# A change to a kernel

A Trainium2 kernel in raw Bass. Each change is traced through the code before it is run; then its result is given, and at the end why.

## The inputs

From the reference program:

~~~python
D_MODEL = 1024
BATCH = 1
SEQ = 512
DEPTH = 1
N_MIXERS = 2
EPS = 1e-6
DSW_PATTERNS = ((128, 1), (512, 4), (2048, 16))
DSW_GROUPS = len(DSW_PATTERNS)
DSW_HEADS = 16
DSW_HEAD_DIM = D_MODEL // DSW_HEADS
DSW_IN_DIM = 3 * DSW_GROUPS * DSW_HEADS * DSW_HEAD_DIM
GLA_HEADS = 4
GLA_DK = D_MODEL // 2
GLA_DV = D_MODEL
GLA_HK = GLA_DK // GLA_HEADS
GLA_HV = GLA_DV // GLA_HEADS
GLA_GATE_RANK = 16
GLA_TAU = 16.0
GLA_CHUNK = 64
GLA_SPLITS = (GLA_DK, 2 * GLA_DK, 2 * GLA_DK + GLA_DV, 2 * GLA_DK + GLA_DV + GLA_GATE_RANK)
GLA_IN_DIM = 2 * GLA_DK + 2 * GLA_DV + GLA_GATE_RANK
FFN_DIM = 2816
CONV_WIDTH = 3
N_ATTN_LAYERS = (DEPTH + 1) // N_MIXERS
N_GLA_LAYERS = DEPTH // N_MIXERS
kernel_name = "hybrid_dilated_attn_gla_convffn_adaln"
_drawn_inputs = setup_inputs
def setup_inputs(seed: int = 0) -> dict:
    key = jax.random.key(seed)
    ks = jax.random.split(key, 20)
    D, F = D_MODEL, FFN_DIM
    def nrm(k, shape, scale):
        return jax.random.normal(k, shape, jnp.float32) * scale
    return {
        "x": nrm(ks[0], (BATCH, SEQ, D), 1.0),
        "c": nrm(ks[1], (BATCH, D), 1.0),
        "w_ada": nrm(ks[2], (DEPTH, D, 6 * D), 0.5 * D ** -0.5),
        "b_ada": nrm(ks[3], (DEPTH, 6 * D), 0.01),
        "norm_mix": 1.0 + nrm(ks[4], (DEPTH, D), 0.01),
        "norm_ffn": 1.0 + nrm(ks[5], (DEPTH, D), 0.01),
        "attn_w_in": nrm(ks[6], (N_ATTN_LAYERS, D, DSW_IN_DIM), D ** -0.5),
        "attn_w_out": nrm(ks[7], (N_ATTN_LAYERS, D, D), D ** -0.5),
        "gla_w_in": nrm(ks[8], (N_GLA_LAYERS, D, GLA_IN_DIM), D ** -0.5),
        "gla_w_gate": nrm(ks[9], (N_GLA_LAYERS, GLA_GATE_RANK, GLA_DK), GLA_GATE_RANK ** -0.5),
        "gla_b_gate": nrm(ks[10], (N_GLA_LAYERS, GLA_DK), 0.01),
        "gla_norm": 1.0 + nrm(ks[11], (N_GLA_LAYERS, GLA_HV), 0.01),
        "gla_w_out": nrm(ks[12], (N_GLA_LAYERS, GLA_DV, D), GLA_DV ** -0.5),
        "ffn_w_up": nrm(ks[13], (DEPTH, D, 2 * F), D ** -0.5),
        "ffn_conv_w": nrm(ks[14], (DEPTH, CONV_WIDTH, F), CONV_WIDTH ** -0.5),
        "ffn_conv_b": nrm(ks[15], (DEPTH, F), 0.01),
        "ffn_w_down": nrm(ks[16], (DEPTH, F, D), F ** -0.5),
        "norm_final": 1.0 + nrm(ks[17], (D,), 0.01),
    }
def setup_inputs(seed=0):
    import zlib
    import numpy as np
    out = dict(_drawn_inputs(seed))
    spreads = {}
    factors = {'b_ada': 6.331, 'norm_mix': 8.0, 'norm_ffn': 8.0, 'ffn_conv_b': 8.0, 'norm_final': 5.746}
    for name, (base, spread) in spreads.items():
        noise = np.random.default_rng([zlib.crc32(name.encode()), seed]).standard_normal(out[name].shape)
        drawn = base * np.exp(spread * noise) if base else spread * noise
        out[name] = __import__('jax').numpy.asarray(drawn.astype(out[name].dtype))
    for name, factor in factors.items():
        out[name] = (out[name] * factor).astype(out[name].dtype)
    return out
~~~

## The kernel

This version passes the check below. Parts that the changes do not touch are left out, as marked.

~~~python
from contextlib import ExitStack
import concourse.bass as bass
from concourse import mybir
F32 = mybir.dt.float32
F32R = mybir.dt.float32r
ACT = mybir.ActivationFunctionType
ALU = mybir.AluOpType
AX = mybir.AxisListType
P = 128
T = 512
D = 1024
KT = D // P
NT = T // P
# ... lines 14 to 18 left out
HALF = T // 2
QUAD = 32
EPS = 1e-6
SCORE_SCALE = float(E) ** -0.5
MASKED = -3.0e38
ROOT_STEPS = 6
# ... lines 25 to 32 left out
MOD = 6 * KT
MIDDLE = (2, 6)
MOD1 = 2 * KT
ADA1 = ((0, 2), (2, 4), (4, 6), (6, 8))
# ... lines 37 to 49 left out
def decoder_layer(nc, x, c, w_ada, b_ada, norm_mix, norm_ffn, attn_w_in, attn_w_out,
# ... lines 51 to 60 left out
    with ctx:
        def tensor(scope, name, shape, dt=F32):
            return scope.enter_context(nc.sbuf_tensor(name, shape, dt))
        def sem(name):
            return ctx.enter_context(nc.semaphore(name))
        xT = tensor(ctx, "xT", [P, KT, T])
# ... lines 67 to 71 left out
        mask = tensor(ctx, "mask", [P, 2, HALF])
# ... lines 73 to 75 left out
        mod = tensor(ctx, "mod", [P, MOD])
        gain = tensor(ctx, "gain", [P, 2, KT])
# ... lines 78 to 91 left out
        probs = tensor(scope_a, "probs", [P, 2, 2, NT, HALF])
# ... lines 93 to 98 left out
        hh = tensor(scope_a, "hh", [P, KT, T], F32R)
        hl = tensor(scope_a, "hl", [P, KT, T], F32R)
        scope_a.close()
        scope_s = ExitStack()
        ada1 = tensor(scope_s, "ada1", [P, 2, KT, D // 2])
        acc1 = tensor(scope_s, "acc1", [P, MOD1 * P])
        x_nat = tensor(scope_s, "x_nat", [P, NT, D])
        xr_nat = tensor(scope_s, "xr_nat", [P, NT, D])
        xr = tensor(scope_s, "xr", [P, KT, T])
# ... lines 108 to 120 stand in the diff
        act_h = tensor(scope_f, "act_h", [P, FT, T], F32R)
        act_l = tensor(scope_f, "act_l", [P, FT, T], F32R)
        gate_in = tensor(scope_f, "gate_in", [P, T])
        gate = tensor(scope_f, "gate", [P, T])
        scope_f.close()
        scope_g = ExitStack()
        tensor(scope_g, "below_act_h", [P, (2 + 1 + 1 + 2 + 2 * KT) * T])
        wh_first = tensor(scope_g, "wh_first", [P, 2, KT, P], F32R)
        wl_first = tensor(scope_g, "wl_first", [P, 2, KT, P], F32R)
        scope_g.close()
        scope_e = ExitStack()
        out_n = tensor(scope_e, "out_n", [P, NT, D])
        nfin = tensor(scope_e, "nfin", [P, D])
        scope_e.close()
        banks = [ctx.enter_context(nc.psum_tensor(f"bank{i}", [P, T], F32)) for i in range(8)]
        proj, score, turn, o_acc = banks[0:2], banks[2:4], banks[4:6], banks[6:8]
# ... lines 137 to 143 stand in the diff
        cond_step, mod_step = sem("cond_step"), sem("mod_step")
        acc1_step, weighted, pool_acc1_step = sem("acc1_step"), sem("weighted"), sem("pool_acc1_step")
        start_turned = sem("start_turned")
        start_taken = sem("start_taken")
# ... lines 148 to 153 stand in the diff
        hh_done, hl_done = sem("hh_done"), sem("hl_done")
        mod1_done, mod1_taken = sem("mod1_done"), sem("mod1_taken")
        same_done = sem("same_done")
        h_ready, l_ready = sem("h_ready"), sem("l_ready")
        strip_done, strip_taken = sem("strip_done"), sem("strip_taken")
        tail_done = sem("tail_done")
        acc_step = sem("acc_step")
        y_done = sem("y_done")
        turned = [sem("turned0"), sem("turned1")]
        turn_taken = [sem("turn_taken0"), sem("turn_taken1")]
        scored, masked, nmax_done, exp_done = sem("scored"), sem("masked"), sem("nmax_done"), sem("exp_done")
        swapped, mix_dve, mix_act = sem("swapped"), sem("mix_dve"), sem("mix_act")
        scaled, pv_done = sem("scaled"), sem("pv_done")
        oa_copied, o_summed, oh_done, ol_done = sem("oa_copied"), sem("o_summed"), sem("oh_done"), sem("ol_done")
        x1_done = sem("x1_done")
        scores_seen, strip_seen = sem("scores_seen"), sem("strip_seen")
        fraw_in = [sem(f"fraw_in{i}") for i in range(FRAW)]
        fh_ready, fl_ready, fstrip_done = sem("fh_ready"), sem("fl_ready"), sem("fstrip_done")
        tap2_done, tap1_done, tap0_done = sem("tap2_done"), sem("tap1_done"), sem("tap0_done")
        gate_done, gated, act_h_done, act_l_done = sem("gate_done"), sem("gated"), sem("act_h_done"), sem("act_l_done")
        x2_done, nat_done, ssq_done, rstd_step, out_done, root_o_done, stored = (
            sem("x2_done"), sem("nat_done"), sem("ssq_done"), sem("rstd_step"), sem("out_done"),
            sem("root_o_done"), sem("stored"))
        gained, out_a_done = sem("gained"), sem("out_a_done")
# ... lines 178 to 192 left out
        out_banks = banks[0:OUT_AHEAD]
        fill_steps = [(o, t) for o in range(OUT_AHEAD) for t in range(KT - 1)]
        X1_STEPS = ([(o, slice(0, T)) for o in range(OUT_AHEAD)] +
                    [(o, slice(HALF * hf, HALF * (hf + 1))) for hf in range(2) for o in range(OUT_AHEAD, OUT_STRIPS)])
        def start_bank(c):
            return banks[(5, 6, 7, 4)[c]]
        BACK_AT = {4: (0,), 5: (1,), 6: (2, 3), 7: (4, 5, 6, 7)}
        def out_part(t, m):
            return t[:, m % 4, T * (m // 4):T * (m // 4 + 1)]
        def y_bank(o):
            return banks[(o + 4) % 8]
        def is_first(n):
            return isinstance(n, int) and n == 0
        def is_last(n):
            return isinstance(n, int) and n == PAIRS - 1
        def qkv_bank(n, par, s):
            return banks[2] if is_first(n) and s == 2 else proj[(par + s) % 2]
# ... lines 210 to 213 left out
                return None
            if is_first(n) and h < 8:
                return h // 2 + 3 if h < 6 else None
            return h // 2 + 2
# ... lines 218 to 224 stand in the diff
            return slice(at, at + n) if isinstance(at, int) else bass.ds(at, n)
        def bodies(eng, body):
            body(0, 0, True, False)
            with eng.Fori(0, (PAIRS - 2) // 2) as m:
# ... lines 229 to 232 left out
        def p_blocks(j):
            tiles = (2 * (j % 2), 2 * (j % 2) + 1)
            return [(b, part) for b in tiles for part in range(2) if not (j == 0 and b == 0 and part == 0)]
        def tile_of(t, f):
            at = slice(f, f + 1) if isinstance(f, int) else bass.ds(f, 1)
# ... lines 238 to 276 left out
        def _(sp):
            sp.dma_start(cond[:, 0, :], c_cols).then_inc(c_in, 16)
            for i in range(NT):
                sp.dma_start(x_nat[:, i, :], x_rows[i]).then_inc(x_in[i], 16)
            ada1_src = ada[:, :, 0:MOD1 * P].rearrange("p t (g n) -> p t g n", g=2)
            def load_ada1(c):
# ... lines 283 to 293 stand in the diff
            load_ada1(0)
            load_first(0)
            load_first(1)
            load_ada1(1)
# ... lines 298 to 300 left out
            def load_strips(n, first):
                for s in range(RING if first else 0, STRIPS):
                    kind, g = strip_of(s)
                    at = {"q": 0, "k": 1, "v": 2}[kind] * GROUPS * D + g * D
                    src = w_qkv[:, :, columns(sp, at + P * n, P)]
                    ada_loads = (4, 7) if first else (2, 5)
                    if s in ada_loads:
                        half = ada_loads.index(s)
                        src_ada = ada[:, half * KT // 2:(half + 1) * KT // 2, columns(sp, MOD1 * P + T * n, T)]
                    sp.wait_ge(h_ready, STRIPS * n + s - RING + 1)
                    sp.wait_ge(l_ready, STRIPS * n + s - RING + 1)
                    if at == 0:
                        sp.sem_inc(strip_seen, 1)
                    sp.dma_start(raw[:, s % RING], src).then_inc(raw_in[s % RING], 16)
                    if s in ada_loads:
                        if not (first and half == 0):
                            sp.wait_ge(acc_step, KT * n + 4 * half)
                        elif first:
                            sp.wait_ge(hl_done, KT)
                        sp.dma_start(ada_raw[:], src_ada).then_inc(ada_in, 16)
            load_strips(0, True)
            with sp.Fori(1, PAIRS) as n:
                load_strips(n, False)
            for o in range(OUT_STRIPS):
                g = QKV_STRIPS + o
                sp.wait_ge(h_ready, g - RING + 1)
                sp.wait_ge(l_ready, g - RING + 1)
                sp.dma_start(raw[:, g % RING], w_o[:, :, P * o:P * (o + 1)]).then_inc(raw_in[g % RING], 16)
            def up_columns(f, u):
                return w_up[:, :, columns(sp, FF * u + P * f, P)]
            for j in range(FRAW):
                sp.wait_ge(h_ready, QKV_STRIPS + OUT_STRIPS - 1 + j)
                sp.wait_ge(l_ready, QKV_STRIPS + OUT_STRIPS - 1 + j)
                sp.dma_start(raw[:, j], up_columns(0, j)).then_inc(fraw_in[j], 16)
            with sp.Fori(1, FT) as f:
                for u in range(2):
                    src = up_columns(f, u)
                    sp.wait_ge(fh_ready, 2 * f + u - FRAW + 1)
                    sp.wait_ge(fl_ready, 2 * f + u - FRAW + 1)
                    sp.dma_start(raw[:, u], src).then_inc(fraw_in[u], 16)
            with sp.Fori(0, FT // 2) as m:
                for u in range(2):
                    j = UP_STRIPS + 2 * m + u
                    src = w_down[columns(sp, 2 * m + u, 1)].rearrange("a p n -> p (a n)")
                    sp.wait_ge(fh_ready, j - FRAW + 1)
                    sp.wait_ge(fl_ready, j - FRAW + 1)
                    sp.dma_start(raw[:, u].rearrange("p t n -> p (t n)"), src).then_inc(fraw_in[u], 16)
            sp.wait_ge(act_l_done, FT)
            sp.wait_ge(fstrip_done, UP_STRIPS)
            sp.dma_start(nfin[:], norm_final.partition_broadcast(P)).then_inc(nfin_in, 16)
            for i in range(NT):
                for m, done in ((i, out_a_done), (i + NT, out_done)):
                    sp.wait_ge(done, i + 1)
                    sp.dma_start(out_rows[i][:, T * (m // 4):T * (m // 4 + 1)], out_part(out_n, m)).then_inc(stored, 16)
            sp.wait_ge(stored, 16 * 2 * NT)
        @block.gpsimd
        def _(pool):
            nc.gpsimd.memset(ident[:], 0.0).then_inc(const_done, 1)
            nc.gpsimd.memset(ones[:], 1.0).then_inc(const_done, 1)
            nc.gpsimd.memset(mask[:], 0.0).then_inc(const_done, 1)
            nc.gpsimd.memset(same[:], 0.0).then_inc(const_done, 1)
            pool.wait_ge(const_done, 4)
            nc.gpsimd.affine_select(out=ident[:], in_=ident[:], compare_op=ALU.not_equal, fill=1.0, base=0,
                                    pattern=[[-1, P]], channel_multiplier=1).then_inc(const_done, 1)
            view = same[:].rearrange("p (a i) -> p a i", i=4)
            nc.gpsimd.affine_select(out=view, in_=view, compare_op=ALU.not_equal, fill=1.0, base=0,
                                    pattern=[[0, P // 4], [-1, 4]], channel_multiplier=1).then_inc(const_done, 1)
            pool.wait_ge(const_done, 6)
            for r in range(4):
                if r:
                    pool.wait_ge(const_done, 6 + 2 * r)
                part = mask[QUAD * r:QUAD * (r + 1), 0]
                nc.gpsimd.affine_select(out=part[:, 0:P], in_=part[:, 0:P], compare_op=ALU.is_ge, fill=MASKED,
                                        base=-r, pattern=[[1, P]], channel_multiplier=-4).then_inc(const_done, 1)
                nc.gpsimd.affine_select(out=part[:, P:HALF], in_=part[:, P:HALF], compare_op=ALU.is_ge, fill=MASKED,
                                        base=r, pattern=[[-1, P]], channel_multiplier=4).then_inc(const_done, 1)
            pool.wait_ge(const_done, 14)
            for g in range(2):
                part = mask[:, 1, P * g:P * (g + 1)]
                nc.gpsimd.affine_select(out=part, in_=part, compare_op=ALU.is_ge, fill=MASKED,
                                        base=0, pattern=[[-1, P]], channel_multiplier=1).then_inc(const_done, 1)
            pool.wait_ge(norm_step, ROOT_STEPS)
            for i in (2, 3):
                nc.gpsimd.tensor_scalar(xr_nat[:, i], x_nat[:, i], root[:, ROOT_STEPS, i:i + 1], 0.0, ALU.mult, ALU.add
                                        ).then_inc(pool_xr_done, 1)
            part = acc1[:, 2 * P * ADA1[1][0]:2 * P * ADA1[1][1]]
            for t in range(1, KT):
                pool.wait_ge(weighted, t + 1)
                if t >= 2:
                    pool.wait_ge(pool_acc1_step, t - 1)
                nc.gpsimd.tensor_tensor(part, ada1_slice(1, 0) if t == 1 else part, ada1_slice(1, t), ALU.add
                                        ).then_inc(pool_acc1_step, 1)
            for t in range(*MIDDLE):
# ... lines 394 to 404 stand in the diff
            for i in range(NT):
                pe.wait_ge(x_in[i], 16)
            for t in range(KT):
                if t >= 4:
                    pe.wait_ge(start_taken, t - 3)
                for i in range(NT):
                    last = nc.tensor.transpose(banks[t % 4][:, P * i:P * (i + 1)], x_nat[:, i, P * t:P * (t + 1)], ident[:])
                last.then_inc(start_turned, 1)
            pe.wait_ge(rows_in, 5 * 16)
            nc.tensor.transpose(banks[4][:, 0:ROWS_A], rows_a[:], ident[0:ROWS_A, 0:ROWS_A])
            nc.tensor.transpose(banks[4][:, P:P + ROWS_B], rows_b[:], ident[0:ROWS_B, 0:ROWS_B]).then_inc(start_turned, 1)
            nc.tensor.matmul(banks[7][:, 0:P], same[:], same[:], start=True, stop=True).then_inc(same_done, 1)
            pe.wait_ge(xr_done, 2)
            pe.wait_ge(pool_xr_done, 2)
            for t in range(KT):
                pe.wait_ge(start_taken, KT + 2 + t - 3 if t >= 4 else KT - 3 + t)
                for i in range(NT):
                    last = nc.tensor.transpose(banks[t % 4][:, P * i:P * (i + 1)], xr_nat[:, i, P * t:P * (t + 1)], ident[:])
                last.then_inc(start_turned, 1)
            def start_modulation(c):
                lo, hi = ADA1[c]
                if c == 1:
                    pe.wait_ge(pool_acc1_step, KT - 1)
                else:
                    pe.wait_ge(acc1_step, KT * max(c, 1))
                for i in range(2 * (hi - lo)):
                    at = P * (2 * lo + i)
                    last = nc.tensor.transpose(start_bank(c)[:, P * i:P * (i + 1)], acc1[:, at:at + P],
                                               ident[:])
                last.then_inc(mod1_done, 1)
            def start_strips(tiles):
                for s, t in [(s, t) for t in tiles for s in range(RING)]:
                    if t == 0:
                        pe.wait_ge(l_ready, s + 1)
                    if s == 0:
                        pe.wait_ge(hl_done, t + 1)
                    bank = qkv_bank(0, 0, s)
                    if t == 0:
                        pe.wait_ge(start_taken, 2 * KT + 2)
                    nc.tensor.matmul(bank[:], wl[:, s, t], hh[:, t], start=(t == 0), stop=False)
                    nc.tensor.matmul(bank[:], wh[:, s, t], hh[:, t], start=False, stop=False)
# ... lines 446 to 454 stand in the diff
                    nc.tensor.matmul(bank[:], wh[:, slot, t], xh[:, t], start=False, stop=False)
                    last = nc.tensor.matmul(bank[:], wh[:, slot, t], xl[:, t], start=False, stop=(t == KT - 1))
                return last
            def make_scores(n, par, d):
# ... lines 459 to 461 left out
                side, tiles = d // 2, (2 * (d % 2), 2 * (d % 2) + 1)
                for b in tiles:
                    at = HALF * (b % 2)
                    if side == 0:
                        lo = P * max(b - 1, 0)
                        for hd in range(2):
                            e = slice(E * hd, E * (hd + 1))
                            last = nc.tensor.matmul(score[hd][:, at + (P if b == 0 else 0):at + HALF],
# ... lines 470 to 529 left out
            def sum_squares(hf):
                pe.wait_ge(sq_added, OUT_STRIPS - 1 + (OUT_STRIPS - OUT_AHEAD) * hf)
# ... lines 532 to 535 left out
            def spread_root(hf):
                pe.wait_ge(diag_done, 2 * (hf + 1))
# ... lines 538 to 584 left out
            for hf in range(2):
                tokens = slice(HALF * hf, HALF * (hf + 1))
                for o in range(OUT_AHEAD, OUT_STRIPS):
                    if hf == 0:
                        pe.wait_ge(l_ready, QKV_STRIPS + o + 1)
                    pe.wait_ge(x1_done, o - OUT_AHEAD + 1 if hf == 0 else o + 1)
                    out_tiles(o, range(KT), tokens).then_inc(tail_done, 1)
                    if hf == 1 and o == OUT_AHEAD:
                        sum_squares(0)
                    if hf == 1 and o == OUT_STRIPS - 2:
                        spread_root(0)
            pe.wait_ge(fl_ready, 2)
            for hf in range(2):
                tokens = slice(HALF * hf, HALF * (hf + 1))
                for t in range(KT):
                    if hf == 0 and t == 3:
# ... lines 601 to 607 stand in the diff
                        last = nc.tensor.matmul(banks[j][:, tokens], wh_first[:, j, t], fl[:, t, tokens],
                                                start=False, stop=(t == KT - 1))
                        if hf == 1 and t == KT - 1:
                            last.then_inc(fstrip_done, 1)
            def up(i):
                for w in range(2):
                    for u in range(2):
# ... lines 615 to 621 left out
                        bank, slot = banks[2 * w + u], 2 * w + u
# ... lines 623 to 666 left out
        def _(act):
# ... lines 668 to 673 left out
            nc.scalar.activation(cond[:, 1], cond[:, 0], ACT.Exp, scale=-1.0).then_inc(cond_step, 1)
# ... lines 675 to 678 left out
            act.wait_ge(const_done, 4)
# ... lines 680 to 684 left out
            for t in range(KT):
                act.wait_ge(start_turned, t + 1)
                nc.scalar.activation(xT[:, t], banks[t % 4][:], ACT.Copy).then_inc(start_taken, 1)
            act.wait_ge(start_turned, KT + 1)
            nc.scalar.activation(cols_a[:], banks[4][:, 0:ROWS_A], ACT.Copy).then_inc(start_taken, 1)
            nc.scalar.activation(cols_b[:], banks[4][:, P:P + ROWS_B], ACT.Copy).then_inc(start_taken, 1)
            for t in range(KT):
                act.wait_ge(start_turned, KT + 2 + t)
                nc.scalar.activation(xr[:, t], banks[t % 4][:], ACT.Copy).then_inc(start_taken, 1)
# ... lines 694 to 704 left out
            def weigh_ada1(t):
                act.wait_ge(ada1_in[4 + t // 2], 32)
                for k in (t, t + 1):
                    nc.scalar.activation(ada1_slice(1, k), ada1_slice(1, k), ACT.Copy, scale=cond[:, 4, k:k + 1]
                                         ).then_inc(weighted, 1)
            def start_high(c):
                act.wait_ge(mod_step, 2 * (c + 1))
                for t in range(*ADA1[c]):
                    nc.scalar.activation(hh[:, t], xr[:, t], ACT.Identity, bias=mod[:, t:t + 1],
                                         scale=gain[:, 0, t:t + 1]).then_inc(hh_done, 1)
                    if t in range(*MIDDLE):
                        act.wait_ge(hl_done, t - 1)
                        nc.scalar.activation(xn[:, t % 2], xr[:, t], ACT.Identity, bias=mod[:, t:t + 1],
                                             scale=gain[:, 0, t:t + 1]).then_inc(xn_done, 1)
# ... lines 719 to 728 stand in the diff
                act.wait_ge(turned[1], turns_before(n) + use + 1)
                nc.scalar.activation(dst, turn[1][:], ACT.Copy).then_inc(turn_taken[1], 1)
            def body(n, par, project, attend):
                before = 2 if project else 0
                for h in range(HALVES):
# ... lines 734 to 749 left out
                    if attend:
                        if h in SCORE_AT:
# ... lines 752 to 754 left out
                            for b in (2 * (d % 2), 2 * (d % 2) + 1):
                                for hd in range(2):
                                    tile = probs[:, hd, side, b, (P if d == 0 and b == 0 else 0):HALF]
                                    last = nc.scalar.activation(tile, tile, ACT.Exp, bias=nmax[:, side, b, hd:hd + 1],
                                                                scale=SCORE_SCALE, accum_out=stat[:, side, b, 1, hd:hd + 1])
                            last.then_inc(exp_done, 1)
                        if h == 8:
                            act.wait_ge(mix_dve, MIX_STEPS * (n - 1) + 3)
                            nc.scalar.activation(mix[:, 3:5], mix[:, 1:3], ACT.Exp, scale=SCORE_SCALE).then_inc(mix_act, 1)
# ... lines 764 to 778 left out
            def square(e):
                o, tokens = X1_STEPS[e]
                act.wait_ge(x1_done, e + 1)
                if e >= 3:
                    act.wait_ge(sq_added, e - 2)
                nc.scalar.activation(sq2[:, e % 2, tokens] if e else sq_sum[:], xT[:, o, tokens], ACT.Square
# ... lines 785 to 796 stand in the diff
            for e in range(4, 8):
                square(e)
                if e == 5:
# ... lines 800 to 824 left out
            def up(i):
                for w in range(2):
                    f = 2 * i + w
                    for u in range(2):
# ... lines 829 to 832 left out
                        if u == 1:
                            act.wait_ge(fstrip_done, j)
                            nc.scalar.activation(gate_in[:], banks[2 * w][:], ACT.Identity, bias=tap(3, f),
                                                 scale=tap(2, f)).then_inc(tap2_done, 1)
# ... lines 837 to 854 left out
            for i in range(NT):
                act.wait_ge(gained, NT)
                act.wait_ge(rstd_step, 3 * (i // 2) + 3)
                nc.scalar.activation(out_part(out_n, i), out_part(out_n, i), ACT.Copy,
                                     scale=root[:, ROOT_STEPS, 2 * NT + i:2 * NT + i + 1]).then_inc(out_a_done, 1)
        @block.vector
        def _(dve):
            dve.wait_ge(cond_step, 1)
            nc.vector.tensor_scalar(cond[:, 2], cond[:, 1], 1.0, None, ALU.add).then_inc(cond_step, 1)
# ... lines 864 to 866 left out
            nc.vector.tensor_tensor(cond[:, 4], cond[:, 0], cond[:, 3], ALU.mult).then_inc(cond_step, 1)
            dve.wait_ge(cond_step, 4)
            def accumulate(c):
                lo, hi = ADA1[c]
# ... lines 871 to 877 stand in the diff
                    else:
                        dve.wait_ge(acc1_step, KT * max(c - 1, 0) + t)
                        nc.vector.scalar_tensor_tensor(part, ada1_slice(c, t), cond[:, 4, t:t + 1], part,
                                                       ALU.mult, ALU.add).then_inc(acc1_step, 1)
            def add_square(e):
                tokens = X1_STEPS[e][1]
# ... lines 884 to 886 left out
                nc.vector.tensor_tensor(sq_sum[:, tokens], sq_sum[:, tokens], sq2[:, e % 2, tokens], ALU.add
                                        ).then_inc(sq_added, 1)
            def inverse_root(q, sums, lo, hi):
                v, y, r = root[:, 1, lo:hi], root[:, 3, lo:hi], root[:, ROOT_STEPS, lo:hi]
                nc.vector.tensor_scalar(v, sums, 1.0 / D, EPS, ALU.mult, ALU.add).then_inc(norm_step, 1)
# ... lines 892 to 894 left out
                nc.vector.tensor_tensor(root[:, 4, lo:hi], y, y, ALU.mult).then_inc(norm_step, 1)
                dve.wait_ge(norm_step, ROOT_STEPS * q + 3)
                nc.vector.tensor_tensor(root[:, 5, lo:hi], root[:, 4, lo:hi], v, ALU.mult).then_inc(norm_step, 1)
                dve.wait_ge(norm_step, ROOT_STEPS * q + 4)
                nc.vector.tensor_scalar(root[:, 0, lo:hi], root[:, 5, lo:hi], -0.5, 1.5, ALU.mult, ALU.add
                                        ).then_inc(norm_step, 1)
                dve.wait_ge(norm_step, ROOT_STEPS * q + 5)
                nc.vector.tensor_tensor(r, y, root[:, 0, lo:hi], ALU.mult).then_inc(norm_step, 1)
                dve.wait_ge(norm_step, ROOT_STEPS * (q + 1))
            dve.wait_ge(row_squares, NT)
            inverse_root(0, root[:, 0, 0:NT], 0, NT)
# ... lines 906 to 918 stand in the diff
            def split_qkv(n, s):
                split_l(h_ready, STRIPS * n + s + 1, raw[:, s % RING], wh[:, qkv_slot(n, s)],
                        wl[:, qkv_slot(n, s)], l_ready)
            dve.sem_inc(masked, 1)
            dve.sem_inc(o_summed, 1)
            def start_gains(c):
                lo, hi = ADA1[c]
                dve.wait_ge(mod1_done, c + 1)
                nc.vector.tensor_reduce(of_tiles(mod_raw, lo, hi),
                                        start_bank(c)[:].rearrange("p (g t n) -> p g t n", g=2, n=P), AX.X, ALU.add
# ... lines 929 to 931 left out
                nc.vector.tensor_tensor(of_tiles(mod, lo, hi), of_tiles(mod_raw, lo, hi), of_tiles(cols_a, lo, hi), ALU.add
                                        ).then_inc(mod_step, 1)
                dve.wait_ge(mod_step, 2 * c + 1)
                nc.vector.scalar_tensor_tensor(gain[:, 0, lo:hi], mod[:, KT + lo:KT + hi], 1.0,
                                               cols_a[:, MOD + lo:MOD + hi], ALU.add, ALU.mult).then_inc(mod_step, 1)
                dve.wait_ge(mod_step, 2 * (c + 1))
            def start_tiles(c):
                for t in range(*ADA1[c]):
                    dve.wait_ge(start_taken, KT + 2 + t + 1)
                    if t >= 2:
                        dve.wait_ge(hl_done, t - 1)
                    nc.vector.tensor_scalar(xn[:, t % 2], xr[:, t], gain[:, 0, t:t + 1], mod[:, t:t + 1],
                                            ALU.mult, ALU.add).then_inc(xn_done, 1)
                    dve.wait_ge(xn_done, t + 1)
                    dve.wait_ge(hh_done, t + 1)
                    nc.vector.tensor_tensor(hl[:, t], xn[:, t % 2], hh[:, t].bitcast(F32), ALU.subtract
                                            ).then_inc(hl_done, 1)
            accumulate(0)
            split_qkv(0, 0)
# ... lines 951 to 956 stand in the diff
            start_gains(2)
            accumulate(3)
            start_gains(3)
# ... lines 960 to 963 left out
            def mask_scores(n, d):
# ... lines 965 to 967 left out
                for b in (2 * (d % 2), 2 * (d % 2) + 1):
                    lo = P if d == 0 and b == 0 else 0
                    for hd in range(2):
                        last = nc.vector.tensor_tensor_reduce(
                            probs[:, hd, side, b, lo:HALF], score[hd][:, HALF * (b % 2) + lo:HALF * (b % 2 + 1)],
# ... lines 973 to 976 left out
                nc.vector.tensor_scalar(nmax[:, side, b:b + 2], stat[:, side, b:b + 2, 0], -SCORE_SCALE, None,
                                        ALU.mult).then_inc(nmax_done, 1)
# ... lines 979 to 986 left out
            def body(n, par, project, attend):
                before = 2 if project else 0
                for h in range(HALVES):
# ... lines 990 to 1014 left out
                    if attend:
                        if h in SCORE_AT:
                            mask_scores(n, SCORE_AT[h])
                        if h == 8:
# ... lines 1019 to 1028 left out
                            nc.vector.tensor_tensor(mix[:, 1], stat[:, :, :, 0], mix[:, 0], ALU.subtract).then_inc(mix_dve, 1)
                            nc.vector.tensor_tensor(mix[:, 2], swap[:, ::-1, :, 0], mix[:, 0],
                                                    ALU.subtract).then_inc(mix_dve, 1)
                        if h == 9:
                            dve.wait_ge(mix_act, n)
                            nc.vector.tensor_tensor(mix[:, 5], stat[:, :, :, 1], mix[:, 3], ALU.mult).then_inc(mix_dve, 1)
                            nc.vector.tensor_tensor(mix[:, 6], swap[:, ::-1, :, 1], mix[:, 4], ALU.mult).then_inc(mix_dve, 1)
                            dve.wait_ge(mix_dve, MIX_STEPS * (n - 1) + 5)
                            nc.vector.tensor_tensor(mix[:, 7], mix[:, 5], mix[:, 6], ALU.add).then_inc(mix_dve, 1)
# ... lines 1038 to 1040 left out
                            nc.vector.tensor_tensor(mix[:, 5], mix[:, 3], mix[:, 8], ALU.mult).then_inc(mix_dve, 1)
# ... lines 1042 to 1052 left out
                if attend:
                    dve.wait_ge(oa_copied, n)
                    nat = "p (b j r) -> p b j r"
                    nc.vector.tensor_tensor(o_sum[:].rearrange(nat, b=NT, r=4), o_a[:].rearrange(nat, b=NT, r=4),
                                            o_acc[1][:].rearrange("p (r b j) -> p b j r", b=NT, r=4),
                                            ALU.add).then_inc(o_summed, 1)
                    dve.wait_ge(oh_done, n)
                    at = bass.ds(n - 1, 1)
                    nc.vector.tensor_tensor(ol[:, at].rearrange("p a n -> p (a n)"), o_sum[:],
                                            oh[:, at].rearrange("p a n -> p (a n)").bitcast(F32),
                                            ALU.subtract).then_inc(ol_done, 1)
# ... lines 1064 to 1067 left out
            dve.wait_ge(mod_step, 2 * len(ADA1) + 1)
            nc.vector.scalar_tensor_tensor(gain[:, 1], mod[:, 4 * KT:5 * KT], 1.0, cols_a[:, MOD + KT:MOD + 2 * KT],
                                           ALU.add, ALU.mult).then_inc(mod_step, 1)
            dve.wait_ge(mod_step, 2 * len(ADA1) + 2)
            def add_attention(e):
                o, tokens = X1_STEPS[e]
# ... lines 1074 to 1077 left out
                nc.vector.scalar_tensor_tensor(xT[:, o, tokens], out_banks[o % 4][:, tokens],
                                               mod[:, 2 * KT + o:2 * KT + o + 1], xT[:, o, tokens],
                                               ALU.mult, ALU.add).then_inc(x1_done, 1)
                if e not in (0, 1, 8):
                    add_square(e - 1)
            def second_root(hf):
                lo = NT + 2 * hf
                dve.wait_ge(sq_summed, hf + 1)
                inverse_root(1 + hf, squares[:, 2 * hf:2 * hf + 2], lo, lo + 2)
                for i in (2 * hf, 2 * hf + 1):
                    nc.vector.tensor_scalar(diag[:, P * i:P * (i + 1)], ident[:], root[:, ROOT_STEPS, NT + i:NT + i + 1],
                                            None, ALU.mult).then_inc(diag_done, 1)
            def second_norm(hf, t):
# ... lines 1091 to 1100 stand in the diff
            for e in range(4, 8):
                add_attention(e)
                if e == 5:
                    split_first(split_l, 0, fl_ready, wl)
# ... lines 1105 to 1123 left out
            def gate_branch(f, w):
                dve.wait_ge(gate_done, f + 1)
                dve.wait_ge(fstrip_done, 2 * f + 2)
                nc.vector.tensor_tensor(gate[:], gate[:], banks[2 * w + 1][:], ALU.mult).then_inc(gated, 1)
                dve.wait_ge(act_h_done, f + 1)
                nc.vector.tensor_tensor(tile_of(act_l, f), gate[:], tile_of(act_h, f).bitcast(F32),
                                        ALU.subtract).then_inc(act_l_done, 1)
            def up(i):
                for w in range(2):
                    f = 2 * i + w
                    for u in range(2):
# ... lines 1135 to 1137 left out
                        if u == 1:
                            for back, done, before in ((1, tap1_done, tap2_done), (2, tap0_done, tap1_done)):
                                dve.wait_ge(before, f + 1)
                                nc.vector.scalar_tensor_tensor(gate_in[:, back:T], banks[2 * w][:, 0:T - back],
                                                               tap(2 - back, f), gate_in[:, back:T],
                                                               ALU.mult, ALU.add).then_inc(done, 1)
# ... lines 1144 to 1151 left out
            def add_ffn(o, tokens=slice(0, T)):
                dve.wait_ge(y_done, o + 1)
                nc.vector.scalar_tensor_tensor(xT[:, o, tokens], y_bank(o)[:, tokens], mod[:, 5 * KT + o:5 * KT + o + 1],
                                               xT[:, o, tokens], ALU.mult, ALU.add).then_inc(x2_done, 1)
            def last_root(pair):
# ... lines 1157 to 1159 left out
                nc.vector.tensor_tensor(root[:, 0, lo:lo + 2], ssq_o[:, at, 0], ssq_o[:, at, 1], ALU.add).then_inc(rstd_step, 1)
# ... lines 1161 to 1209 left out
~~~

## The check

Each version is built for the chip and then run in the instruction-level simulator with its race detector on. The run must end, and the outputs must be finite and agree with the reference within bounds. A version can fail by a data race, a semaphore race, a deadlock, NaN or inf, wrong values, a read of memory that it has not written, or a refusal by the build. The simulator fills memory that was never written with NaN and refuses most reads of bytes that still belong to an earlier tile. The race detector takes semaphore waits and drains, with what follows from them, as order. Queue order serves between TensorE's matmuls and transposes, except in the row-tile case below; on another engine it does not order a compute instruction's write after an earlier compute instruction's read, whatever the distance. It also counts as data races, when nothing orders them, two engines on one PSUM bank and 32-partition quadrant, reads included; two matmuls from different row tiles of one tiling mode into one bank and quadrant; and two Pool instructions in which different Q7 cores both read or both write the same 16 partitions, the cores being counted from each operand's start partition. A wait on an engine's compute instruction covers its earlier compute instructions. Most reads of SBUF or PSUM bytes last written under another tensor's name are refused, padding included.

## Change 1, to the kernel above

~~~diff
--- before.py
+++ after.py
@@ -108,13 +108,14 @@
         rows_a = tensor(scope_s, "rows_a", [ROWS_A, P])
         rows_b = tensor(scope_s, "rows_b", [ROWS_B, P])
         xn = tensor(scope_s, "xn", [P, 2, T])
+        other = tensor(scope_s, "other", [P, P])
         same = tensor(scope_s, "same", [4, P])
         scope_s.close()
         scope_f = ExitStack()
         sq2 = tensor(scope_f, "sq2", [P, 2, T])
         sq_sum = tensor(scope_f, "sq_sum", [P, T])
         diag = tensor(scope_f, "diag", [P, T])
-        xn2 = tensor(scope_f, "xn2", [P, 2, HALF])
+        xn2 = tensor(scope_f, "xn2", [P, 4, HALF])
         xs2 = tensor(scope_f, "xs2", [P, 2, HALF])
         fh = tensor(scope_f, "fh", [P, KT, T], F32R)
         fl = tensor(scope_f, "fl", [P, KT, T], F32R)
@@ -137,7 +138,7 @@
         squares = banks[5]
         x_in = [sem(f"x_in{i}") for i in range(NT)]
         c_in, rows_in, nfin_in = sem("c_in"), sem("rows_in"), sem("nfin_in")
-        ada1_in = [sem(f"ada1_in{i}") for i in range(KT)]
+        ada1_in = [sem(f"ada1_in{i}") for i in range(len(ADA1) * KT // 2)]
         raw_in = [sem(f"raw_in{i}") for i in range(RING)]
         ada_in = sem("ada_in")
         const_done = sem("const_done")
@@ -148,6 +149,7 @@
         sq_done, sq_summed, sq_added = sem("sq_done"), sem("sq_summed"), sem("sq_added")
         row_squares = sem("row_squares")
         norm_step, root_done = sem("norm_step"), sem("root_done")
+        low_done = [sem("low_done0"), sem("low_done1")]
         pool_xr_done, shifted = sem("pool_xr_done"), sem("shifted")
         xr_done, diag_done, spread_done = sem("xr_done"), sem("diag_done"), sem("spread_done")
         xn_done = sem("xn_done")
@@ -218,7 +220,9 @@
         def out_slot(o):
             return {2: 3, 3: 2}.get(o, o % FRING)
         def ada1_slice(c, t):
-            return ada1[:, c % 2, t]
+            if c < 2:
+                return ada1[:, c, t]
+            return (x_nat, xr_nat)[c - 2][:, t // 2, D // 2 * (t % 2):D // 2 * (t % 2 + 1)]
         def of_tiles(t, lo, hi):
             return t[:, 0:MOD1].rearrange("p (g t) -> p g t", g=2)[:, :, lo:hi]
         def columns(eng, at, n):
@@ -283,11 +287,13 @@
                 lo, hi = ADA1[c]
                 for t in range(KT):
                     if c == 2:
-                        sp.wait_ge(acc1_step, t + 1)
+                        sp.wait_ge(xr_done, 2)
+                        sp.wait_ge(pool_xr_done, 2)
+                        sp.wait_ge(start_turned, KT)
                     if c == 3:
-                        sp.wait_ge(pool_acc1_step, max(t, 1))
+                        sp.wait_ge(start_turned, 2 * KT + 1)
                     sp.dma_start(ada1_slice(c, t).rearrange("p (g n) -> p g n", g=2), ada1_src[:, t, :, P * lo:P * hi]
-                                 ).then_inc(ada1_in[4 * (c % 2) + t // 2], 16)
+                                 ).then_inc(ada1_in[4 * c + t // 2], 16)
             def load_first(s):
                 sp.dma_start(raw[:, s], w_qkv[:, :, 2 * GROUPS * D + s * D:2 * GROUPS * D + s * D + P]
                              ).then_inc(raw_in[s], 16)
@@ -394,11 +400,11 @@
                 pool.wait_ge(xn_done, t + 1)
                 nc.gpsimd.tensor_tensor(hl[:, t], xn[:, t % 2], hh[:, t].bitcast(F32), ALU.subtract).then_inc(hl_done, 1)
             for hf in range(2):
-                for t in range(KT):
-                    pool.wait_ge(shifted, KT * hf + t + 1)
-                    nc.gpsimd.tensor_tensor(fl[:, t, HALF * hf:HALF * (hf + 1)], xs2[:, t % 2],
-                                            fh[:, t, HALF * hf:HALF * (hf + 1)].bitcast(F32), ALU.subtract
-                                            ).then_inc(hl_done, 1)
+                for t in range(0, KT, 2):
+                    tokens = slice(HALF * hf, HALF * (hf + 1))
+                    pool.wait_ge(shifted, (KT * hf + t) // 2 + 1)
+                    nc.gpsimd.tensor_tensor(fl[:, t, tokens], xs2[:, t // 2 % 2], fh[:, t, tokens].bitcast(F32),
+                                            ALU.subtract).then_inc(low_done[0], 1)
         @block.tensor
         def _(pe):
             pe.wait_ge(const_done, 16)
@@ -446,9 +452,13 @@
                     last = nc.tensor.matmul(bank[:], wh[:, s, t], hl[:, t], start=False, stop=(t == KT - 1))
                     if t == KT - 1:
                         last.then_inc(strip_done, 1)
-            for c, tiles in enumerate(ADA1):
-                start_modulation(c)
-                start_strips(range(*tiles))
+            start_modulation(0)
+            start_strips((0, 1))
+            start_modulation(1)
+            start_modulation(2)
+            start_strips((2, 3))
+            start_modulation(3)
+            start_strips((4, 5, 6, 7))
             def half_strip(bank, slot, half, xh, xl):
                 for t in range(half * KT // 2, (half + 1) * KT // 2):
                     nc.tensor.matmul(bank[:], wl[:, slot, t], xh[:, t], start=(t == 0), stop=False)
@@ -601,7 +611,7 @@
                         sum_squares(1)
                     if hf == 0 and t == 6:
                         spread_root(1)
-                    pe.wait_ge(hl_done, KT * (hf + 1) + t + 1)
+                    pe.wait_ge(low_done[t % 2], (KT * hf + t) // 2 + 1)
                     for j in range(2):
                         nc.tensor.matmul(banks[j][:, tokens], wl_first[:, j, t], fh[:, t, tokens], start=(t == 0), stop=False)
                         nc.tensor.matmul(banks[j][:, tokens], wh_first[:, j, t], fh[:, t, tokens], start=False, stop=False)
@@ -719,10 +729,11 @@
             split_qkv(0, 0)
             split_qkv(0, 1)
             weigh_ada1(0)
+            weigh_ada1(2)
             start_high(0)
-            for t in (2, 4, 6):
-                weigh_ada1(t)
             split_qkv(0, 2)
+            weigh_ada1(4)
+            weigh_ada1(6)
             for c in (1, 2, 3):
                 start_high(c)
             def take_turn(n, use, dst):
@@ -785,12 +796,14 @@
                                      ).then_inc(sq_done, 1)
             def high_part(hf, t):
                 tokens = slice(HALF * hf, HALF * (hf + 1))
-                act.wait_ge(xn_done, KT * (hf + 1) + t + 1)
+                n = KT * hf + t
+                act.wait_ge(xn_done, KT + n + 1)
                 shift = mod[:, 3 * KT + t:3 * KT + t + 1]
-                nc.scalar.activation(fh[:, t, tokens], xn2[:, t % 2], ACT.Identity, bias=shift).then_inc(hh_done, 1)
-                if KT * hf + t >= 2:
-                    act.wait_ge(hl_done, KT * (hf + 1) + t - 1)
-                nc.scalar.activation(xs2[:, t % 2], xn2[:, t % 2], ACT.Identity, bias=shift).then_inc(shifted, 1)
+                nc.scalar.activation(fh[:, t, tokens], xn2[:, t % 4], ACT.Identity, bias=shift).then_inc(hh_done, 1)
+                if t % 2 == 0:
+                    if n >= 4:
+                        act.wait_ge(low_done[0], (n - 4) // 2 + 1)
+                    nc.scalar.activation(xs2[:, t // 2 % 2], xn2[:, t % 4], ACT.Identity, bias=shift).then_inc(shifted, 1)
             for o in range(OUT_AHEAD):
                 split_out(split_h, OUT_AHEAD + o, h_ready, wh)
                 square(o)
@@ -871,7 +884,7 @@
                 part = acc1[:, 2 * P * lo:2 * P * hi]
                 for t in range(KT):
                     if t % 2 == 0:
-                        dve.wait_ge(ada1_in[4 * (c % 2) + t // 2], 32 * (1 + c // 2))
+                        dve.wait_ge(ada1_in[4 * c + t // 2], 32)
                     if t == 0:
                         nc.vector.tensor_scalar(part, ada1_slice(c, 0), cond[:, 4, 0:1], None, ALU.mult
                                                 ).then_inc(acc1_step, 1)
@@ -906,13 +919,6 @@
             for i in range(2):
                 nc.vector.tensor_scalar(xr_nat[:, i], x_nat[:, i], root[:, ROOT_STEPS, i:i + 1], None, ALU.mult
                                         ).then_inc(xr_done, 1)
-            dve.wait_ge(same_done, 1)
-            dve.wait_ge(const_done, 16)
-            nc.vector.tensor_scalar(xn[:, 0, 0:P], banks[7][:, 0:P], 1.0, -MASKED, ALU.subtract, ALU.mult
-                                    ).then_inc(same_done, 1)
-            dve.wait_ge(same_done, 2)
-            nc.vector.tensor_tensor(mask[:, 1, P:HALF], mask[:, 1, P:HALF], xn[:, 0, 0:P], ALU.min).then_inc(same_done, 1)
-            dve.wait_ge(same_done, 3)
             def split_l(ready, value, src, high, dst, done):
                 dve.wait_ge(ready, value)
                 nc.vector.tensor_tensor(dst, src, high.bitcast(F32), ALU.subtract).then_inc(done, 1)
@@ -951,6 +957,12 @@
             start_gains(0)
             split_qkv(0, 1)
             start_tiles(0)
+            dve.wait_ge(same_done, 1)
+            dve.wait_ge(const_done, 16)
+            nc.vector.tensor_scalar(other[:], banks[7][:, 0:P], 1.0, -MASKED, ALU.subtract, ALU.mult).then_inc(same_done, 1)
+            dve.wait_ge(same_done, 2)
+            nc.vector.tensor_tensor(mask[:, 1, P:HALF], mask[:, 1, P:HALF], other[:], ALU.min).then_inc(same_done, 1)
+            dve.wait_ge(same_done, 3)
             split_qkv(0, 2)
             accumulate(2)
             start_gains(1)
@@ -1091,10 +1103,17 @@
                 tokens = slice(HALF * hf, HALF * (hf + 1))
                 if t == 0:
                     dve.wait_ge(spread_done, hf + 1)
-                if KT * hf + t >= 2:
-                    dve.wait_ge(shifted, KT * hf + t - 1)
-                nc.vector.scalar_tensor_tensor(xn2[:, t % 2], xT[:, t, tokens], gain[:, 1, t:t + 1],
+                n = KT * hf + t
+                if n >= 4:
+                    dve.wait_ge(low_done[1] if t % 2 else shifted, (n - 4) // 2 + 1)
+                nc.vector.scalar_tensor_tensor(xn2[:, t % 4], xT[:, t, tokens], gain[:, 1, t:t + 1],
                                                o_acc[hf][:, 0:HALF], ALU.mult, ALU.mult).then_inc(xn_done, 1)
+                if t in (2, 4, 6, 7):
+                    odd = t - 1 if t < 7 else 7
+                    dve.wait_ge(hh_done, KT * (hf + 1) + odd + 1)
+                    nc.vector.scalar_tensor_tensor(fl[:, odd, tokens], xn2[:, odd % 4], mod[:, 3 * KT + odd:3 * KT + odd + 1],
+                                                   fh[:, odd, tokens].bitcast(F32), ALU.add, ALU.subtract
+                                                   ).then_inc(low_done[1], 1)
             for o in range(OUT_AHEAD):
                 add_attention(o)
                 split_out(split_l, OUT_AHEAD + o, l_ready, wl)
~~~

### Trace

1. Inventory of the diff, in order.
   - Tensors: `other` [P,P] is added in `scope_s` and moves `same`. `xn2` grows from 2 to 4 half rows in `scope_f`.
   - `ada1_in` becomes 16 semaphores, and `low_done` is a new pair.
   - `ada1_slice`: c=2 lives in `x_nat` and c=3 in `xr_nat`.
   - SP: new waits before the loads for c=2 and c=3, with index `4*c + t//2`.
   - Pool: only even `fl` tiles, incrementing `low_done[0]`.
   - PE: modulation and strips reordered; the up-projection waits on `low_done[t % 2]`.
   - ACT: weighing reordered; `high_part` uses `xn2[:, t % 4]` and writes `xs2` for even t only.
   - DVE: `accumulate` waits for 32; the mask block moves after `start_tiles(0)` and writes `other`; `second_norm` writes the odd `fl` tiles.

2. Loads for c=2 overwrite `x_nat`. Its readers are the first PE transposes, the two DVE scalings, the two Pool scalings, and the producers behind `row_squares`. SP waits `start_turned` KT=8, `xr_done` 2 and `pool_xr_done` 2. DVE waited `row_squares` NT before the root, so the squares are covered too. For c=3, `start_turned` counts 8 (x) + 1 (rows) + 8 (xr) = 17 = `2 * KT + 1`, so all `xr_nat` reads are finished. Each slice is [P,512], viewed as g=2, n=256, which matches `P*(hi-lo)` = 256. Both DMAs and readers use the same tensor name.

3. Could the SP waits block something PE needs? `rows_in` 80 must come before `start_turned` 9. The row loads are in lines left out, so their place in SP's or another queue cannot be judged. `accumulate(2)` waits `ada1_in[8 + t//2]` for 32, which is two DMAs of 16 each, the full count for both. The weighed c=1 slices still use `ada1_in[4..7]` at 32.

4. Mask block: `other` is written by `tensor_scalar` from `banks[7]` after `same_done` 1, and read after `same_done` 2. Does PE overwrite bank 7 early? `start_bank(2)` is bank 7, and `start_modulation(2)` waits `acc1_step` 16, which needs `accumulate(2)`. DVE issues that after `dve.wait_ge(same_done, 3)`, so the read has finished. The old block wrote `xn[:, 0, 0:P]`; removing it leaves `xn` with fewer writers.

5. PE order: modulation 1, then 2, then strips (2,3). `start_modulation(2)` needs `accumulate(2)`, issued by DVE before `start_gains(1)`. That accumulation depends on `start_tiles(0)` and on the loads of step 2, none of which needs strips (2,3). Modulation 1 increments `mod1_done` to 2 before modulation 2 makes it 3, so the gains still read the right bank. No cycle shows in the printed lines.

6. `xn2` reuse, n = 8*hf+t. For n=4 DVE waits `shifted` 1: ACT has read slot 0 for tile 0 twice by then, `fh` first and `xs2` second, and a wait on ACT's instruction covers its earlier ones. For n=5 it waits `low_done[1]` 1, the odd tile 1 done at t=2. n=8 waits `shifted` 3 (tiles 0, 2, 4), the last use of slot 0. n=9 waits `low_done[1]` 3 (tile 5), n=11 waits 4 (tile 7). n=15 waits 6, tile 3 of the second half, issued at t=4. All match.

7. `xs2` and `fl` counts. At n=4 ACT waits `low_done[0]` 1, and at n=14 it waits 6, which is tile 10's count; slot 1 was last used by tile 10. Pool's tile 14 waits `shifted` 8. DVE at t=7 reads `xn2[:, 3]` just written: `hh_done` 16 for hf=0 follows ACT's wait on `xn_done` 16, so that read is ordered. PE waits 1,1,2,2,... and 8 at n=15, equal to the eight increments of each semaphore. `spread_root(1)` at t=6 needs only low tiles 0 to 5, and tile 5 is issued at DVE's t=6, so there is no cycle.

8. Which addresses does the `xn2` growth move? `scope_f`, in units of T floats (2 KiB per partition): `sq2` 0–2, `sq_sum` 2–3, `diag` 3–4, `xn2` formerly 4–5 and now 4–6, `xs2` now 6–7, `fh` 7–15, `fl` 15–23, `act_h` from 23. The spacer is unchanged: `below_act_h` has (2+1+1+2+2*KT) = 22 T. That was exactly the old distance to `act_h`. Both scopes start at the same stack base if no allocation lies between them, and the printed lines show `scope_f.close()` directly before `scope_g`.

9. So `wh_first`, of 2*8*128 = 2048 floats = 4 T, lies at 22–26. Unit 22–23 is now `fl[:, 7]`. In detail, `fl[:, 7, 0:256]` shares its bytes with `wh_first[:, 0, 0]` and `wh_first[:, 0, 1]`; `fl[:, 7, 256:512]` shares with `wh_first[:, 0, 2]` and `[:, 0, 3]`.

10. Are those lifetimes disjoint? `split_first` fills the first slot around e=5, before the up-projection. PE reads `wh_first[:, j, t]` for all t in both halves, after `pe.wait_ge(fl_ready, 2)`. DVE writes `fl[:, odd, tokens]` with odd=7 at the end of each half. The lifetimes overlap.

11. Is the DVE write of `fl[:, 7, 0:256]` ordered after PE's hf=0, t=0 read of `wh_first[:, 0, 0]`? DVE's waits in `second_norm` on the way are `spread_done` 1, `shifted`, `low_done[1]` and `hh_done` 16. `spread_done` 1 comes from `spread_root(0)`, issued in the tail at hf=1, o=OUT_STRIPS-2, before the up-projection. `shifted` and `hh_done` come from ACT, whose waits in `high_part` are `xn_done` and `low_done[0]` from Pool. One more wait leads back to a PE matmul of hf=0: `second_root(1)`, called before `second_norm(0, 5)`, waits `sq_summed` 2, which PE increments in `sum_squares(1)` at hf=0, t=3. PE for its part waits `low_done[0]` 1 at t=0, which precedes tile 7. So this write is ordered after that read; it is the second half's write of `fl[:, 7, 256:512]` that has no edge after PE's hf=1 reads of `wh_first[:, 0, 2]` and `[:, 0, 3]`.

12. Later, at hf=1, t=0, PE reads `wh_first[:, 0, 0]` after having waited `low_done[1]` 4, that is, after `fl[:, 7, 0:256]` landed. Those bytes were last written under the name `fl`, which would be refused, and the product would be wrong as well.

13. Space: `act_h` and everything above it rise by 2 KiB, and `scope_s` grows by 512 bytes, perhaps towards `hh`. Totals cannot be formed, since many tensors are left out.

14. Ranking: the overlap of `wh_first` with `fl[:, 7]` is certain from the printed sizes. It should appear in the second half, with the refused read; the DVE write of `fl[:, 7, 256:512]` is unordered against PE reads there too. The hidden SBUF total is a lesser risk. The forecast is a data race.

Verdict before the run: it fails with a data race (chance of passing: 4 in 100).

### Result

The version failed with a semaphore race.

~~~text
SemaphoreRace: DVE (I-4196) increments semaphore 148:xn_done from 6 to 7 and is not ordered after Pool (I-436)'s wait for it >= 6, which can be met by Activation (I-3264) (incremented it to 6) and also by this update: on hardware the wait may pass after either.
~~~

## Why change 1 failed

Another version passed the same check. Against the failing version:

~~~diff
--- before.py
+++ after.py
@@ -125,7 +125,7 @@
         gate = tensor(scope_f, "gate", [P, T])
         scope_f.close()
         scope_g = ExitStack()
-        tensor(scope_g, "below_act_h", [P, (2 + 1 + 1 + 2 + 2 * KT) * T])
+        tensor(scope_g, "below_act_h", [P, (2 + 1 + 1 + 2 + 1 + 2 * KT) * T])
         wh_first = tensor(scope_g, "wh_first", [P, 2, KT, P], F32R)
         wl_first = tensor(scope_g, "wl_first", [P, 2, KT, P], F32R)
         scope_g.close()
@@ -150,6 +150,7 @@
         row_squares = sem("row_squares")
         norm_step, root_done = sem("norm_step"), sem("root_done")
         low_done = [sem("low_done0"), sem("low_done1")]
+        middle_xn, middle_low = sem("middle_xn"), sem("middle_low")
         pool_xr_done, shifted = sem("pool_xr_done"), sem("shifted")
         xr_done, diag_done, spread_done = sem("xr_done"), sem("diag_done"), sem("spread_done")
         xn_done = sem("xn_done")
@@ -201,6 +202,12 @@
         BACK_AT = {4: (0,), 5: (1,), 6: (2, 3), 7: (4, 5, 6, 7)}
         def out_part(t, m):
             return t[:, m % 4, T * (m // 4):T * (m // 4 + 1)]
+        def outer_before(t):
+            return t if t < MIDDLE[1] else t - (MIDDLE[1] - MIDDLE[0])
+        def low_of(t):
+            if MIDDLE[0] <= t < MIDDLE[1]:
+                return middle_low, t - MIDDLE[0] + 1
+            return hl_done, outer_before(t) + 1
         def y_bank(o):
             return banks[(o + 4) % 8]
         def is_first(n):
@@ -322,7 +329,7 @@
                         if not (first and half == 0):
                             sp.wait_ge(acc_step, KT * n + 4 * half)
                         elif first:
-                            sp.wait_ge(hl_done, KT)
+                            sp.wait_ge(*low_of(KT - 1))
                         sp.dma_start(ada_raw[:], src_ada).then_inc(ada_in, 16)
             load_strips(0, True)
             with sp.Fori(1, PAIRS) as n:
@@ -397,8 +404,9 @@
                 nc.gpsimd.tensor_tensor(part, ada1_slice(1, 0) if t == 1 else part, ada1_slice(1, t), ALU.add
                                         ).then_inc(pool_acc1_step, 1)
             for t in range(*MIDDLE):
-                pool.wait_ge(xn_done, t + 1)
-                nc.gpsimd.tensor_tensor(hl[:, t], xn[:, t % 2], hh[:, t].bitcast(F32), ALU.subtract).then_inc(hl_done, 1)
+                pool.wait_ge(middle_xn, t - MIDDLE[0] + 1)
+                nc.gpsimd.tensor_tensor(hl[:, t], xn[:, t % 2], hh[:, t].bitcast(F32), ALU.subtract
+                                        ).then_inc(middle_low, 1)
             for hf in range(2):
                 for t in range(0, KT, 2):
                     tokens = slice(HALF * hf, HALF * (hf + 1))
@@ -443,7 +451,7 @@
                     if t == 0:
                         pe.wait_ge(l_ready, s + 1)
                     if s == 0:
-                        pe.wait_ge(hl_done, t + 1)
+                        pe.wait_ge(*low_of(t))
                     bank = qkv_bank(0, 0, s)
                     if t == 0:
                         pe.wait_ge(start_taken, 2 * KT + 2)
@@ -723,9 +731,9 @@
                     nc.scalar.activation(hh[:, t], xr[:, t], ACT.Identity, bias=mod[:, t:t + 1],
                                          scale=gain[:, 0, t:t + 1]).then_inc(hh_done, 1)
                     if t in range(*MIDDLE):
-                        act.wait_ge(hl_done, t - 1)
+                        act.wait_ge(*low_of(t - 2))
                         nc.scalar.activation(xn[:, t % 2], xr[:, t], ACT.Identity, bias=mod[:, t:t + 1],
-                                             scale=gain[:, 0, t:t + 1]).then_inc(xn_done, 1)
+                                             scale=gain[:, 0, t:t + 1]).then_inc(middle_xn, 1)
             split_qkv(0, 0)
             split_qkv(0, 1)
             weigh_ada1(0)
@@ -797,7 +805,7 @@
             def high_part(hf, t):
                 tokens = slice(HALF * hf, HALF * (hf + 1))
                 n = KT * hf + t
-                act.wait_ge(xn_done, KT + n + 1)
+                act.wait_ge(xn_done, outer_before(KT) + n + 1)
                 shift = mod[:, 3 * KT + t:3 * KT + t + 1]
                 nc.scalar.activation(fh[:, t, tokens], xn2[:, t % 4], ACT.Identity, bias=shift).then_inc(hh_done, 1)
                 if t % 2 == 0:
@@ -945,10 +953,10 @@
                 for t in range(*ADA1[c]):
                     dve.wait_ge(start_taken, KT + 2 + t + 1)
                     if t >= 2:
-                        dve.wait_ge(hl_done, t - 1)
+                        dve.wait_ge(*low_of(t - 2))
                     nc.vector.tensor_scalar(xn[:, t % 2], xr[:, t], gain[:, 0, t:t + 1], mod[:, t:t + 1],
                                             ALU.mult, ALU.add).then_inc(xn_done, 1)
-                    dve.wait_ge(xn_done, t + 1)
+                    dve.wait_ge(xn_done, outer_before(t) + 1)
                     dve.wait_ge(hh_done, t + 1)
                     nc.vector.tensor_tensor(hl[:, t], xn[:, t % 2], hh[:, t].bitcast(F32), ALU.subtract
                                             ).then_inc(hl_done, 1)
~~~

`xn_done` has two incrementing engines. DVE counts tiles 0, 1, 6, 7, ACT the middle tiles 2 to 5. Pool's wait for tile 5 is `pool.wait_ge(xn_done, t + 1)`, value 6. DVE's tile 6 waits `hl_done` for `t - 1` = 5, which shows only Pool's tile 4 finished. So with the count at 5, either ACT's tile 5 or DVE's tile 6 can make it 6.

Before the change PE ran `start_strips` on (4, 5), waiting `hl_done` 6, ahead of `start_modulation(3)`. `mod1_done` 4 therefore followed Pool's tile 5, and `start_gains(3)` held DVE behind it. The change puts `start_modulation(3)` after `start_strips((2, 3))`, which proves only `hl_done` 4.

`hl_done` has the same flaw: DVE's tile 6 may supply the count meant for Pool's tile 5.

The repair cures it. `middle_xn` and `middle_low` have one incrementer each, and `low_of` and `outer_before` renumber the waits.

A chip can be harmed: the engines run independently and synchronise only through semaphores, as the Trainium skill's architecture page states. Pool could then read `xn[:, 1]` still holding tile 3. The ambiguity rule comes from the message; the missing edge from the code.

The trace in hindsight. Step 5 went wrong. It took up the PE reorder, "modulation 1, then 2, then strips (2,3)", and closed with "No cycle shows", testing only for deadlock and for the order of the `mod1_done` counts. It never listed the waits that `start_modulation(3)` used to follow, nor who increments `xn_done` and `hl_done`. The printed `start_high`, `start_tiles` and Pool's `MIDDLE` loop show two engines on each, and `hl_done` 5 against Pool's wait for 6.

Steps 8 to 12 found a separate flaw. The tensors below `act_h` come to 23 T against `below_act_h` at 22 T, so `fl[:, 7]` overlaps the start of `wh_first`. The arithmetic recounts correctly. No run shows that failure, since the check stopped in the start phase. The passing version does not have it: its spacer adds `+ 1`, giving 23 T.

Step 14 ranked that overlap first, although the race sits in the earlier start phase, so a data race was forecast where a semaphore race came first.

To carry over. When a change reorders one engine's queue, list the waits that used to stand before each moved increment. Then, for every semaphore with two incrementing engines, check that the other engine's next increment is still ordered after each wait or after the increments that the wait counted.
